# A change to a kernel

A Trainium2 kernel in raw Bass. Each change is traced through the code before it is run; then its result is given, and at the end why.

## The inputs

From the reference program:

~~~python
D_MODEL = 2048
BATCH = 1
SEQ = 256
DEPTH = 1
N_Q_HEADS = 16
N_KV_HEADS = 4
Q_GROUP = N_Q_HEADS // N_KV_HEADS
HEAD_DIM = 128
WINDOW = 128
BLOCK = 128
ATTN_WIDTH = N_Q_HEADS * HEAD_DIM
KV_WIDTH = N_KV_HEADS * HEAD_DIM
SSM_WIDTH = D_MODEL // 2
SSM_GROUP = 16
SSM_GROUPS = SSM_WIDTH // SSM_GROUP
SSM_STATE = 64
DT_MIN = 1e-3
DT_MAX = 1e-1
PEER_HEADS = 8
N_KEYS = 128
N_EXPERTS = N_KEYS * N_KEYS
PEER_QDIM = 256
PEER_HALF = PEER_QDIM // 2
PEER_TOPK = 16
PEER_TOKEN_BLOCK = 128
RMS_EPS = 1e-6
IN_WIDTH = ATTN_WIDTH + 2 * KV_WIDTH + SSM_WIDTH + 2 * D_MODEL
IN_SPLITS = (ATTN_WIDTH, ATTN_WIDTH + KV_WIDTH, ATTN_WIDTH + 2 * KV_WIDTH,
             ATTN_WIDTH + 2 * KV_WIDTH + SSM_WIDTH,
             ATTN_WIDTH + 2 * KV_WIDTH + SSM_WIDTH + D_MODEL)
MIX_WIDTH = D_MODEL
ATTN_WIDTH_2 = MIX_WIDTH // 2
REC_WIDTH = MIX_WIDTH - ATTN_WIDTH_2
N_ATTN_HEADS = 8
V_HEAD_DIM = ATTN_WIDTH_2 // N_ATTN_HEADS
QK_NOPE_DIM = 128
QK_ROPE_DIM = 64
Q_BLOCK = 128
def setup_inputs(seed=0):
    out = dict(first_inputs(seed))
    for name, value in second_inputs(seed + 1).items():
        if name != "x":
            out[name + "_2"] = value
    return out
def setup_inputs(seed=0):
    import zlib
    import numpy as np
    out = dict(_drawn_inputs(seed))
    spreads = {}
    factors = {'mix_norm_g': 3.569,
     'q_norm_g': 6.414,
     'k_norm_g': 6.442,
     'attn_sink': 3.943,
     'ssm_a_re': 64.0,
     'q_norm_g_2': 2.703,
     'k_head_norm_g_2': 2.68,
     'b_rgate_2': 6.192,
     'b_igate_2': 2.901,
     'ffn_norm_g_2': 7.547,
     'ssm_b_re': 2.902,
     'ssm_b_im': 2.893,
     'ssm_c_re': 2.805,
     'ssm_c_im': 2.923,
     'ffn_norm_g': 4.398,
     'conv_b_2': 3.257,
     'attn_out_norm_g_2': 2.903,
     'rec_out_norm_g_2': 2.909}
    for name, (base, spread) in spreads.items():
        noise = np.random.default_rng([zlib.crc32(name.encode()), seed]).standard_normal(out[name].shape)
        drawn = base * np.exp(spread * noise) if base else spread * noise
        out[name] = __import__('jax').numpy.asarray(drawn.astype(out[name].dtype))
    for name, factor in factors.items():
        out[name] = (out[name] * factor).astype(out[name].dtype)
    return out
~~~

## The kernel

This version passes the check below. Parts that the changes do not touch are left out, as marked.

~~~python
from contextlib import ExitStack
import numpy as np
import concourse.bass as bass
from concourse import mybir
F32 = mybir.dt.float32
I32 = mybir.dt.int32
U32 = mybir.dt.uint32
ALU = mybir.AluOpType
ACT = mybir.ActivationFunctionType
AX = mybir.AxisListType.X
ds = bass.ds
P = 128
T = 256
NT = T // P
D = 2048
KD = D // P
SLOTS = 8
SLOT = 2048
KS = 4
EPS = 1e-6
ROUND = 12582912.0
TWO_PI_BELOW = float(np.nextafter(np.float32(2 * np.pi), np.float32(0)))
HUGE = 1e30
NQ, NKV, HD, WINDOW = 16, 4, 128, 128
GQ = NQ // NKV
SSM_W = 1024
SSM_K = SSM_W // P
PAIRS = 4
NKEY, TOPK, PH = 128, 16, 8
UNITS = NT * PH
TOK_G = P // TOPK
GRP = P // TOK_G
RING = 8
GATHERS = 2 * UNITS * TOPK
DENSE = 32
SKIP = 32768
Q_LORA, KV_LORA, ROPE, NH2 = 512, 256, 64, 8
NOPE = 128
QKD = NOPE + ROPE
W_C = Q_LORA + KV_LORA + ROPE
REC = 1024
CONV = 4
LRU_C = 8.0
ROPE_THETA = 10000.0
PI_A, PI_B = 6.28125, 0.0019340515136718750
PI_C = float(2 * np.pi - PI_A - PI_B)
R_U, R_QKV, R_GATE, R_GLU, R_AO, R_WO, R_PQ = 0, 1, 4, 8, 10, 12, 14
R_IN2, R_MID, R_WO2, R_PQ2 = 16, 19, 20, 22
B_U, B_QKV, B_GLU, B_AO, B_WO, B_PQ = 0, 1, 8, 12, 14, 16
# ... lines 50 to 62 stand in the diff
    def add(self, ins):
        ins.then_inc(self.sem, 1)
        self.n += 1
        return self.n
    def wait(self, upto=None):
        upto = self.n if upto is None else upto
        if upto:
            self.eng.wait_ge(self.sem, upto)
    def link(self, ins):
        self.add(ins)
        self.wait()
    def clear(self):
        self.wait()
        self.eng.sem_clear(self.sem)
        self.n = 0
def down_place(u, k):
    return TOPK + (u - 1) * 2 * TOPK + 2 * k + 1 if u else k
def up_place(u, g):
    return TOPK + u * 2 * TOPK + 2 * g if u < UNITS - 1 else GATHERS - TOPK + g
def quarter_at(n):
    return min(4 + max(n - TOPK, 0) * 3 // 2, 4 * DENSE)
def turned_at(n):
    u, g = divmod(n, GRP)
    return 2 * u + g // 8 if u and g % 8 == 7 and 2 * u + g // 8 < UNITS else None
GATE_T = 8
GATE_N = P // GATE_T
GATE_AT = {101 + 2 * i: i for i in range(GATE_N)} | {136 + 2 * i: GATE_N + i for i in range(GATE_N)}
FIRST_UP = 169
# ... lines 91 to 97 stand in the diff
        def sb(name, cols, dt=F32):
            return ctx.enter_context(nc.sbuf_tensor(name, [P, cols], dt))
        def sem(name):
            return ctx.enter_context(nc.semaphore(name))
        wring = sb("wring", SLOTS * SLOT)
        big = sb("big", SLOTS * SLOT)
        xs = sb("xs", NT * D)
        hs = sb("hs", NT * D)
        ht = sb("ht", KD * T)
        sc = sb("sc", 7168)
        cn = sb("cn", 912)
        wslot = wring[:, :].rearrange("p (s c) -> p s c", s=SLOTS)
        gslot = big[:, :].rearrange("p (s c) -> p s c", s=SLOTS)
        x = xs[:, :].rearrange("p (t c) -> p t c", t=NT)
        h = hs[:, :].rearrange("p (t c) -> p t c", t=NT)
        hT = ht[:, :].rearrange("p (k n) -> p k n", k=KD)
        uT = hs[:, 0:2048].rearrange("p (k n) -> p k n", k=SSM_K)
        yT = hs[:, 2048:4096].rearrange("p (k n) -> p k n", k=SSM_K)
        proj = big[:, 0:14336].rearrange("p (t c) -> p t c", t=NT)
        C_K, C_V, C_GA, C_GB = 2048, 2560, 3072, 5120
        ident = cn[:, 0:128]
        iota_t = cn[:, 128:384]
        mask_b = cn[:, 384:386]
        mask_c = cn[:, 416:544]
        quarter = cn[:, 544:546]
        nslope = cn[:, 546:562]
        sink = cn[:, 562:578]
        nsink = cn[:, 578:594]
        ssm_d = cn[:, 594:602]
        stat = cn[:, 602:634]
        iota16 = cn[:, 128:144]
        ones_c = cn[:, 636:637]
        par = cn[:, 640:752]
        tok_mod = cn[:, 752:760]
        tok_div = cn[:, 760:776]
        col_mask = cn[:, 776:904].rearrange("p (r c) -> p r c", r=4)
        row_a = cn[:, 904:912]
        psum = [ctx.enter_context(nc.psum_tensor(f"bank{i}", [P, 512], F32)) for i in range(8)]
        dense_bank = psum[0:4]
        tb = psum[4:6]
        mb = psum[6:8]
        x_loaded = sem("x_loaded")
        small_loaded = sem("small_loaded")
        wfull = [sem(f"wfull{b}") for b in range(SLOTS)]
        wused = [sem(f"wused{b}") for b in range(SLOTS)]
# ... lines 143 to 268 left out
        gain = sc[:, 0:D]
# ... lines 270 to 277 left out
        two = lambda r: sc[:, r[0]:r[1]].rearrange("p (c n) -> p c n", c=2)
        bre_e, bim_e, z_in, z_out, zi_e, phase, whole = map(two, (rA, rB, rZI, rZ, rE, rF, rR))
        states = (two(rD), two(rD2))
        b_pad = sc[:, rBP[0]:rBP[1]].rearrange("p (d a q f c) -> p d a q f c", d=2, a=2, q=PAIRS, f=2)
        b_t = sc[:, rBT[0]:rBT[1]].rearrange("p (d a n) -> p d a n", d=2, a=2)
        q_and_d = lambda s: (s // 4 * 2 + s % 2, s // 2 % 2)
        c_t = sc[:, rCT[0]:rCT[1]].rearrange("p (d a n) -> p d a n", d=2, a=2)
        c_p = sc[:, rCP[0]:rCP[1]].rearrange("p (j d q c) -> p j d q c", j=2, d=2, q=PAIRS)
        prm = sc[:, rPR[0]:rPR[1]].rearrange("p (j n) -> p j n", j=4)
# ... lines 287 to 289 left out
        pw = [sc[0:64, i * 128:(i + 1) * 128] for i in range(14)]
        step2 = sc[0:64, 1800:1802]
        (rQK, rSQ, rGQ, rQT, rVN, rDI, rS, rPT, rSM) = cut(0, [1280, 1280, 640, 1280, 256, 512, 768, 512, 64])
        qk = sc[:, rQK[0]:rQK[1]].rearrange("p (t j c) -> p t j c", t=NT, j=GQ + 1)
        qk_sq = sc[:, rSQ[0]:rSQ[1]]
        g_qk = sc[:, rGQ[0]:rGQ[1]].rearrange("p (j c) -> p j c", j=GQ + 1)
        qkT = sc[:, rQT[0]:rQT[1]].rearrange("p (j n) -> p j n", j=GQ + 1)
        v_sb = sc[:, rVN[0]:rVN[1]].rearrange("p (t c) -> p t c", t=NT)
        dist = sc[:, rDI[0]:rDI[1]].rearrange("p (t n) -> p t n", t=NT)
        NB = 3
        prob = sc[:, rS[0]:rS[1]].rearrange("p (i n) -> p i n", i=NB)
        probT = sc[:, rPT[0]:rPT[1]].rearrange("p (i k n) -> p i k n", i=2, k=NT)
        sm = sc[:, rSM[0]:rSM[1]]
# ... lines 303 to 308 left out
        dense_w = wring[:, 0:DENSE * T].rearrange("p (r n) -> p r n", r=DENSE)
# ... lines 310 to 313 left out
        hot_a = wring[:, 9216:9216 + GATE_T * DENSE].rearrange("p (n c) -> p n c", n=GATE_T)
        (rW2, rCA, rCB, rV, rIF, rTP, rPF, rIU, rPU, rP2, rIX, rIM, rGT, rSS, rAC, rGE, rWT, rWR, rDI2, rUI, rGM, rTM,
         rSL, rBL, rDO, rON, rTR, rCH, rRW, rRC, rHT, rKF, rKU, rFL) = cut(0, [256, 256, 256, 32, 32, 32, 32, 32, 16, 32, 16, 16, 32, 8, 32, 32, 16, 128, 256, 256,
                                  256, 768, 768, 1024, 2048, 128, 128, 1, 128, 4, DENSE, DENSE, DENSE, 16])
        assert rFL[1] <= 7168
        sub = lambda r: sc[:, r[0]:r[1]]
        usub = lambda r: sc[:, r[0]:r[1]].bitcast(U32)
        d_idx, u_idx, gate_m = usub(rDI2), usub(rUI), sub(rGM)
        tok_sel = sub(rTM).rearrange("p (t a n) -> p t a n", t=NT, a=3)
# ... lines 323 to 350 left out
        th_g, rr_g, ii_g = (sc[:, 2048 * i:2048 * (i + 1)] for i in range(3))
        k3 = lambda t: t.rearrange("p (k n) -> p k n", k=8)
        sq_g = big[:, 8832:10880]
        par_rows = sc[0:80, 6144:6272]
# ... lines 355 to 357 left out
        kn2 = sc[:, 0:2048].rearrange("p (t h c) -> p t h c", t=NT, h=NH2)
        krh = sc[:, 2048:3072].rearrange("p (t h c) -> p t h c", t=NT, h=NH2)
        qr2 = sc[:, 3072:4096].rearrange("p (t h c) -> p t h c", t=NT, h=NH2)
        qk2_sq = big[:, 1664:1664 + 3072]
        rope_t = big[:, 1664:1664 + 1024].rearrange("p (i t h c) -> p i t h c", i=2, t=NT, h=NH2)
        heads = (sc[:, 4096:6144], big[:, 1664:3712])
# ... lines 364 to 370 left out
        prob2 = (sc[:, 6144:6144 + W_S], sc[:, 6656:6656 + W_S])
# ... lines 372 to 380 left out
        w_ukv = a["w_ukv_2"][0].rearrange("(k p) n -> p k n", p=P)
        w_out2 = a["w_out_2"][0].rearrange("(k p) n -> p k n", p=P)
        w_in = a["w_in"][0].rearrange("(k p) n -> p k n", p=P)
        w_ao = a["w_attn_o"][0].rearrange("(k p) n -> p k n", p=P)
        w_ga = a["glu_w_a"][0].rearrange("(k p) n -> p k n", p=P)
        w_gb = a["glu_w_b"][0].rearrange("(k p) n -> p k n", p=P)
        w_out = a["w_out"][0].rearrange("(k p) n -> p k n", p=P)
        block = ctx.enter_context(nc.Block())
        @block.sync
        def _(sp):
            def fill(b, src, r):
                if not (isinstance(r, int) and r == 0):
                    sp.wait_ge(wused[b], uses(b, r))
                n = src.shape[1] * src.shape[2]
                dst = wslot[:, b, 0:n].rearrange("p (k n) -> p k n", k=src.shape[1])
                sp.dma_start(dst, src).then_inc(wfull[b], 16)
            def fill_round(w, r, col):
                for b in range(SLOTS):
                    k = (b % 4) * KS
                    fill(b, w[:, k:k + KS, ds(col + (b // 4) * 512, 512)], r)
            for t in range(NT):
                sp.dma_start(x[:, t, :], a["x"][0, t * P:(t + 1) * P, :]).then_inc(x_loaded, 16)
            fill_round(w_in, R_U, 3072)
            with sp.Fori(0, 3) as i:
                fill_round(w_in, i + R_QKV, i * 1024)
            with sp.Fori(0, 4) as i:
                fill_round(w_in, i + R_GATE, i * 1024 + 4096)
            with sp.Fori(0, 2) as i:
                for b in range(SLOTS):
                    w = w_ga if b % 4 < 2 else w_gb
                    k = (b % 2) * KS
                    fill(b, w[:, k:k + KS, ds(i * 1024 + (b // 4) * 512, 512)], i + R_GLU)
            with sp.Fori(0, 2) as i:
                fill_round(w_ao, i + R_AO, i * 1024)
            with sp.Fori(0, 2) as i:
                fill_round(w_out, i + R_WO, i * 1024)
            def query_weights(r_pq, w):
                for i in range(CHUNKS):
                    b, r = query_slot(i, r_pq)
                    sp.wait_ge(wused[b], r)
                    sp.dma_start(wslot[:, b, :], w[i]).then_inc(wfull[b], 16)
            query_weights(R_PQ, a["peer_w_query"])
            def dense_experts(layer, r_pq, down_t, up_t):
                sp.wait_ge(pop_dve, 5 * layer + 5)
                for r in range(DENSE):
# ... lines 426 to 432 stand in the diff
                for m in range(DENSE):
                    b, n = m % 2, layer * DENSE + m
                    if m < 2:
                        sp.wait_ge(sdn_used, (layer + 1) * DENSE)
                    else:
                        sp.wait_ge(sup_used, n - 1)
                    for j in range(4):
                        c, r = divmod(4 * m + j, DENSE)
                        key = sp.value_load(dense_u[0:1, r:r + 1], min_val=0, max_val=NKEY - 1)
                        sp.dma_start(sup[:, b, j, :], up_t[c][ds(key, 1)].rearrange("r p c -> (r p) c")).then_inc(
                            sup_full[b], 16)
                sp.wait_ge(sup_used, DENSE * (layer + 1))
            dense_experts(0, R_PQ, a["dense_down"], a["dense_up"])
            for r in range(3):
                for b in range(SLOTS):
                    k, g = (b % 4) * KS, b // 4
                    lo, hi = ((0, 512), (512, W_C))[g] if r == 0 else (W_C + (2 * r - 2 + g) * 512,
                                                                     W_C + (2 * r - 1 + g) * 512)
                    fill(b, w_in2[:, k:k + KS, lo:hi], R_IN2 + r)
            for b in range(3):
# ... lines 453 to 459 stand in the diff
                    k = k0 + (b % 2) * KS
                    fill(b, w_out2[:, k:k + KS, (b // 2) * 512:(b // 2 + 1) * 512], R_WO2 + r)
            query_weights(R_PQ2, a["peer_w_q_2"])
            dense_experts(1, R_PQ2, a["dense_down_2"], a["dense_up_2"])
            sp.wait_ge(x_dense, 16)
            sp.wait_ge(x_rows, 48)
            sp.dma_start(out[0, 0:P, :], x[:, 0, :]).then_inc(out_done, 16)
            for j in range(4):
                sp.wait_ge(x_rows, 48 + 4 * (j + 1))
                sp.dma_start(out[0, P + 32 * j:P + 32 * j + 32, :],
                             x[32 * j:32 * j + 32, 1, :]).then_inc(out_done, 16)
            sp.wait_ge(out_done, 16 * 5)
        @block.gpsimd
        def _(pool):
            st = Steps(pool, pls)
            st.add(pool.memset(ident, 0.0))
            st.add(pool.memset(cn[:, 384:546], 0.0))
            st.add(pool.memset(big[:, 16128:16384], 0.0))
            st.add(pool.memset(ones_c, 1.0))
            st.wait()
            st.add(pool.affine_select(out=ident, in_=ident, compare_op=ALU.not_equal, fill=1.0, base=0,
                                      pattern=[[-1, P]], channel_multiplier=1))
            st.link(pool.iota(iota_t, pattern=[[1, T]], base=0, channel_multiplier=0,
                             allow_small_or_imprecise_dtypes=True))
            for half in range(2):
                rows = slice(64 * half, 64 * half + 64)
                st.link(pool.memset(mask_b[rows, half:half + 1], 1.0))
                of_half = mask_c[rows, :].rearrange("p (q f c) -> p q f c", q=PAIRS, f=2)[:, :, half, :]
                st.link(pool.memset(of_half, 1.0))
            st.add(pool.memset(quarter[:, 1:2], 0.25))
            for i in range(NQ):
                st.add(pool.memset(nslope[:, i:i + 1], -float(2.0 ** (-8.0 * (i + 1) / NQ))))
            st.wait()
            pool.sem_inc(consts_ready, 1)
            with pool.Fori(0, SSM_K) as k:
                pool.wait_ge(bc_loaded, k * BC + BC)
                pool.wait_ge(bt_done, k + 1)
                for d in range(2):
                    for part in range(2):
                        pool.tensor_tensor(
                            b_pad[:, d, part], b_st[:, part, d].unsqueeze(2).broadcast_to([P, PAIRS, 2, 16]),
                            mask_b.unsqueeze(1).unsqueeze(3).broadcast_to([P, PAIRS, 2, 16]),
                            ALU.mult).then_inc(bpad_ready, 1)
            pool.wait_ge(y_evac, SSM_K + 1)
            st.link(pool.iota(dist, pattern=[[P, NT], [-1, T]], base=0, channel_multiplier=1,
# ... lines 505 to 511 left out
            def slot_free(layer, m):
# ... lines 513 to 519 left out
                if m < TOPK:
                    pool.wait_ge(dots_done, layer * UNITS * TOPK + m + 1)
                elif m >= GATHERS - TOPK:
                    pool.wait_ge(up_used, layer * UNITS * GRP + m - (GATHERS - TOPK) + (UNITS - 1) * GRP + 1)
                elif (m - TOPK) % 2 == 0:
                    pool.wait_ge(up_used, layer * UNITS * GRP + (m - TOPK) // 2 + 1)
                else:
                    pool.wait_ge(dots_done, layer * UNITS * TOPK + TOPK + (m - TOPK) // 2 + 1)
# ... lines 528 to 542 left out
            def gathers(layer, down, up):
                base = layer * UNITS
                for u in range(UNITS + 1):
                    for k in range(TOPK):
# ... lines 547 to 551 left out
                        if u < UNITS:
                            if k == 0:
                                pool.wait_ge(stage_ready, base + u + 1)
                            i = u * TOPK + k
# ... lines 556 to 573 left out
        def _(pe):
            def dense_slot(b, r, lhs, used, kt=KD, w_cols=512):
# ... lines 576 to 579 left out
                pe.wait_ge(wfull[b], uses(b, r) * 16 + 16)
# ... lines 581 to 586 left out
                mm.then_inc(wused[b], 1)
            def dense_slot_T(b, r, rhs, used):
# ... lines 589 to 591 left out
                pe.wait_ge(wfull[b], uses(b, r) * 16 + 16)
# ... lines 593 to 598 left out
                mm.then_inc(wused[b], 1)
# ... lines 600 to 681 left out
            def glu_part(b, r, used, kk):
# ... lines 683 to 691 left out
                if kk == KS - 1:
                    mm.then_inc(wused[b], 1)
# ... lines 694 to 774 left out
            def list_product(layer):
                pe.wait_ge(pop_dve, 5 * layer + 4)
                pe.matmul(tb[1][:, P:P + DENSE], ones_m, sub(rHT), start=True, stop=True).then_inc(pop_pe, 1)
            def turn_early(n):
                pe.wait_ge(spread_ready, n + 1)
                pe.matmul(tb[0][:, 256:256 + GRP], sub(rCA)[:, 0:P], tok_div, start=True, stop=True).then_inc(turned, 1)
            def query_chunk(layer, r_pq, b_pq, i):
                b, r = query_slot(i, r_pq)
                pe.wait_ge(pair_evac[i % 4 // 2], 2 * b_pq + (2 * (i // 4) + i % 2 - 1 if i >= 4 else 0))
                pe.wait_ge(wfull[b], 16 * r + 16)
                for part in range(4):
# ... lines 786 to 788 left out
                    if part == 3:
                        mm.then_inc(wused[b], 1)
# ... lines 791 to 808 left out
            def peer_scores(layer, r_pq, b_pq):
                transpose_tiles(h, h_ready, 2 + 4 * layer)
                pe.wait_ge(tb_evac, batches[0])
                for i in range(CHUNKS):
                    query_chunk(layer, r_pq, b_pq, i)
                key_scores(layer, b_pq, CHUNKS - 1)
                pe.wait_ge(sk_evac, CHUNKS * (layer + 1))
            def down_quarter(layer, i):
                r, part = divmod(i, 4)
                bank = dense_out[r // 2 % 2]
                if part == 0:
                    pe.wait_ge(sdn_full[r % 2], 16 * (layer * (DENSE // 2) + r // 2 + 1))
                    if r % 2 == 0 and r >= 4:
                        pe.wait_ge(dd_evac, layer * (DENSE // 2) + r // 2 - 1)
# ... lines 823 to 827 left out
            def up_part(layer, i):
                c, r = divmod(i, DENSE)
                m = i // 4
                if i == 0:
                    pe.wait_ge(dd_evac, (layer + 1) * (DENSE // 2))
# ... lines 833 to 835 left out
                if r % 4 == 0:
                    pe.wait_ge(sup_full[m % 2], 64 * (layer * (DENSE // 2) + m // 2 + 1))
                for t in range(NT):
                    mm = pe.matmul(dense_out[t][:, :], dense_w[:, r, t * P:(t + 1) * P], sup[:, m % 2, r % 4, :],
                                   start=(r == 0), stop=(r == DENSE - 1))
                if r % 4 == 3:
                    mm.then_inc(sup_used, 1)
            def turn_indices(n):
                pe.wait_ge(spread_ready, n + 1)
                pe.matmul(turn_bank[:, 0:GRP], sub(rCA)[:, 0:P], tok_div, start=True, stop=True).then_inc(turned, 1)
# ... lines 846 to 848 left out
            def turn_selections(layer, t):
# ... lines 850 to 852 left out
                for j in range(3):
                    tr = pe.transpose(gate_bank[:, j * P:(j + 1) * P], tok_sel[:, t, j, :], ident)
                tr.then_inc(sel_done, 1)
            def dense_gates(layer, hb):
                n, bank = layer * NT * GATE_N + hb, dense_out[hb // 2 % 2]
                pe.wait_ge(hot_ready, 2 * n + 2)
                if hb == 0:
                    pe.wait_ge(dd_evac, (layer + 1) * (DENSE // 2))
# ... lines 861 to 929 left out
            for b in range(SLOTS):
                dense_slot(b, R_IN2, hT, 2 * B_IN2, w_cols=512 if b < 4 else W_C - 512)
            for b in range(SLOTS):
                dense_slot_T(b, R_IN2 + 1, hT, 2 * (B_IN2 + 1))
            for b in range(SLOTS):
                if b == 4:
                    lru_gates()
                dense_slot_T(b, R_IN2 + 2, hT, 2 * (B_IN2 + 2))
# ... lines 938 to 948 left out
            for b in range(7):
                pair = b % 2
                pe.wait_ge(pair_evac[pair], 2 * (B_UQ + b // 2))
                pe.wait_ge(wfull[b], 16 * (uses(b, R_MID) + 1))
# ... lines 953 to 957 left out
                mm.then_inc(wused[b], 1)
            pe.sem_inc(wused[7], 1)
# ... lines 960 to 1016 left out
        def _(act):
# ... lines 1018 to 1063 left out
            for g in range(2):
                act.wait_ge(wused[4 * g + 3], R_U + 1)
# ... lines 1066 to 1069 left out
            def dense_evac(r, g, dest, col, n=512):
                act.wait_ge(wused[4 * g + 3], uses(4 * g + 3, r) + 1)
# ... lines 1072 to 1114 left out
            def attention_head(j, g, r, used):
# ... lines 1116 to 1143 left out
                act.wait_ge(wused[4 * g + 3], r + 1)
# ... lines 1145 to 1152 left out
            def peer_soft(u, b):
                act.wait_ge(topk_v, u + 1)
                act.activation(sub(rGT)[:, b * TOPK:(b + 1) * TOPK], sub(rTP)[:, b * TOPK:(b + 1) * TOPK], ACT.Exp,
                               bias=sub(rSS)[:, b:b + 1], accum_out=sub(rSS)[:, 2 + b:3 + b]).then_inc(topk_e, 1)
            def peer_head(layer, g, keys, r_pq, gain_after):
# ... lines 1158 to 1167 left out
                for i in range(CHUNKS):
                    b, r = query_slot(i, r_pq)
                    act.wait_ge(wused[b], r + 1)
# ... lines 1171 to 1179 left out
            def dense_gelu(layer, p):
                act.wait_ge(sdn_used, layer * DENSE + 2 * p + 2)
                act.activation(dense_w[:, 2 * p:2 * p + 2, :].rearrange("p r n -> p (r n)"), dense_out[p % 2][:, :],
                               ACT.Gelu).then_inc(dd_evac, 1)
            def second_one_hots(layer, hb):
# ... lines 1185 to 1190 left out
                i2, gate, minus = ([row[:, c + i:c + i + 1] for i in range(GATE_T)]
                                   for row in (selT[:, t, 1], selT[:, t, 2], tok_sel[:, t, 0]))
# ... lines 1193 to 1204 left out
            def row_gelu(n, b):
                act.wait_ge(dots_done, (n + 1) * TOPK)
                act.activation(sub(rGE)[:, b * TOPK:(b + 1) * TOPK], sub(rAC)[:, b * TOPK:(b + 1) * TOPK],
                               ACT.Gelu).then_inc(gelu_ready, 1)
            def peer_units(layer):
                base = layer * UNITS
                for u in range(UNITS):
                    for k in range(TOPK):
                        n, ahead = u * TOPK + k, 2 * u + k // 8
# ... lines 1214 to 1249 left out
            for g in range(2):
                n = 512 if g == 0 else W_C - 512
                dense_evac(R_IN2, g, c2, g * 512, n)
            act.wait_ge(c_msq, 1)
            act.activation(stat[:, 20:24], stat[:, 16:20], ACT.Sqrt).then_inc(c_rms, 1)
            def evac_T(r, g, dst):
                act.wait_ge(wused[4 * g + 3], uses(4 * g + 3, r) + 1)
# ... lines 1257 to 1260 left out
            evac_T(R_IN2 + 1, 0, xrT)
            evac_T(R_IN2 + 1, 1, xrT)
            evac_T(R_IN2 + 2, 0, ygT)
# ... lines 1264 to 1277 left out
            evac_T(R_IN2 + 2, 1, ygT)
# ... lines 1279 to 1292 left out
            def up_evac(b):
                act.wait_ge(wused[b], uses(b, R_MID) + 1)
# ... lines 1295 to 1344 left out
        def _(v):
# ... lines 1346 to 1367 left out
            bcast = lambda i: step2.unsqueeze(2).broadcast_to([64, 2, 64])
# ... lines 1369 to 1409 left out
            def ssm_tile(k):
# ... lines 1411 to 1413 left out
                v.tensor_tensor(c_t.rearrange("p d a n -> p (d a) n"),
                                mb[0][:, :].rearrange("p (j n) -> p j n", j=4),
                                mask_c.unsqueeze(1).broadcast_to([P, 4, P]), ALU.mult).then_inc(ct_evac, 1)
                v.wait_ge(ct_evac, k + 1)
                f = [prm[:, 2 + j, :].rearrange("p (d n) -> p d n", d=2)[:, :, ds(k * 4, 4)]
                     .unsqueeze(3).broadcast_to([P, 2, PAIRS, 32]) for j in range(2)]
                c = [c_t[:, :, j, :].rearrange("p d (q c) -> p d q c", q=PAIRS) for j in range(2)]
                t4 = [sc[:, r[0] + 256 * j:r[0] + 256 * (j + 1)] for r in (rA, rB) for j in range(2)]
# ... lines 1422 to 1431 left out
                for s in range(8):
                    q, d = q_and_d(s)
                    zr_e = states[s % 2]
                    both = lambda t: t.unsqueeze(1).broadcast_to([P, 2, T])
                    e = direction(rot[:, s % 2], d)
                    radius = prm[:, 0, ds(k * 4 + (d * 32 + q), 1)].broadcast_to([P, T])
# ... lines 1438 to 1471 left out
            st.add(v.tensor_reduce(tok_mod, ident.rearrange("p (g i) -> p i g", i=TOK_G), AX, ALU.add))
            st.add(v.tensor_reduce(tok_div, ident.rearrange("p (g i) -> p g i", i=TOK_G), AX, ALU.add))
            st.add(v.tensor_reduce(row_a, ident.rearrange("p (i k) -> p i k", k=TOPK), AX, ALU.add))
# ... lines 1475 to 1491 left out
            def attention_head(j, g, r, used):
# ... lines 1493 to 1497 left out
                st.link(v.tensor_reduce(sm[:, 0:10], qk_sq.rearrange("p (r c) -> p r c", c=HD), AX, ALU.add))
# ... lines 1499 to 1501 left out
                st.link(v.tensor_tensor(rows, rows, sm[:, 30:40].unsqueeze(2).broadcast_to([P, 10, HD]), ALU.mult))
                v.tensor_tensor(qk, qk, g_qk.unsqueeze(1).broadcast_to([P, NT, GQ + 1, HD]),
                                ALU.mult).then_inc(qk_ready, 1)
                def logits(u):
# ... lines 1506 to 1511 left out
                    st.link(v.tensor_reduce(sm[:, 40:41], prob[:, u % NB, :], AX, ALU.max, negate=True))
# ... lines 1513 to 1521 left out
                for u in range(UA):
                    if u >= 2:
                        take_o(u - 2)
                    if u == 4:
                        v.wait_ge(wused[4 * g + 1], r + 1)
# ... lines 1527 to 1547 left out
            with v.Fori(0, 2) as i:
                for g in range(2):
                    v.wait_ge(wused[4 * g + 3], i + R_AO + 1)
# ... lines 1551 to 1562 left out
            def add_to_x(r):
                with v.Fori(0, 2) as i:
                    for g in range(2):
                        v.wait_ge(wused[4 * g + 3], i + r + 1)
# ... lines 1567 to 1573 left out
            def choose_keys(layer, u, s):
                val, iu = sub(rV), usub(rIU)
                src, alt = kscore[:, u * 256 + s * P:u * 256 + (s + 1) * P], sub(rW2)[:, s * P:(s + 1) * P]
# ... lines 1577 to 1584 left out
            def square_scores(layer, part):
                some = slice(4 * part, 4 * part + 4)
                v.wait_ge(sk_evac, CHUNKS * layer + 4 * part + 4)
                for t in range(NT):
                    ins = v.scalar_tensor_tensor(squares[:, t, some], first_scores[:, t, some], 0.0,
                                                 first_scores[:, t, some], ALU.max, ALU.mult)
                ins.then_inc(pop_dve, 1)
            def rank_keys(layer):
                rank, col = sub(rRC)[:, 0:1], sub(rRC)[:, 1:2]
                more, tied = sub(rCA)[:, 0:P], sub(rCA)[:, P:2 * P]
                v.wait_ge(pop_pe, 3 * layer + 1)
                v.tensor_copy(pop, tb[0][:, 0:P]).then_inc(pop_dve, 1)
                v.wait_ge(pop_pe, 3 * layer + 2)
                st.link(v.tensor_copy(col, tb[1][:, 0:1]))
                st.add(v.tensor_scalar(more, pop, col, None, ALU.is_gt))
                st.link(v.scalar_tensor_tensor(tied, pop, col, below, ALU.is_equal, ALU.mult))
                st.link(v.tensor_tensor(more, more, tied, ALU.add))
                st.link(v.tensor_reduce(rank, more, AX, ALU.add))
                v.tensor_scalar(sub(rHT), iota_t[:, 0:DENSE], rank, chan, ALU.is_equal, ALU.mult).then_inc(pop_dve, 1)
            def list_keys(layer):
                v.wait_ge(pop_pe, 3 * layer + 3)
                st.add(v.tensor_copy(dense_keys, tb[1][:, P:P + DENSE]))
                st.link(v.tensor_copy(dense_u, tb[1][:, P:P + DENSE]))
                v.sem_inc(pop_dve, 1)
            def choose_pairs(u):
                val, cand = sub(rV), sub(rCA)
                b = u % 2
                c3 = cand.rearrange("p (a b) -> p a b", a=TOPK)
                st.link(v.tensor_tensor(c3, val[:, 0:16].unsqueeze(2).broadcast_to([P, 16, 16]),
                                        val[:, 16:32].unsqueeze(1).broadcast_to([P, 16, 16]), ALU.add))
                top = sub(rTP)[:, b * TOPK:(b + 1) * TOPK]
                pos = usub(rPU)
                st.link(v.max(top[:, 0:8], cand))
                st.add(v.max_index(pos[:, 0:8], top[:, 0:8], cand))
                st.link(v.match_replace(sub(rCB), top[:, 0:8], cand, -HUGE))
                st.link(v.max(top[:, 8:16], sub(rCB)))
                v.tensor_scalar(sub(rSS)[:, b:b + 1], top[:, 0:1], -1.0, None, ALU.mult).then_inc(topk_v, 1)
                st.link(v.max_index(pos[:, 8:16], top[:, 8:16], sub(rCB)))
            def decode(unit, u):
                b, t, hd = u % 2, u // PH, u % PH
                iu, p2, pos = usub(rIU), usub(rP2), usub(rPU)
                cols = slice(hd * TOPK, (hd + 1) * TOPK)
                mine = slice(u * TOPK, (u + 1) * TOPK)
                st.add(v.tensor_scalar(p2[:, 0:16], pos, 4, None, ALU.logical_shift_right))
# ... lines 1629 to 1642 stand in the diff
                st.link(v.tensor_tensor(match, tok_sel[:, t, 0, cols].unsqueeze(2).broadcast_to([P, TOPK, DENSE]),
                                        dense_keys.unsqueeze(1).broadcast_to([P, TOPK, DENSE]), ALU.is_equal))
                st.link(v.tensor_reduce(sub(rFL), match, AX, ALU.max))
                st.link(v.scalar_tensor_tensor(sub(rIM), sub(rFL), float(SKIP), sub(rIX), ALU.mult, ALU.add))
                v.tensor_copy(d_idx[:, mine], sub(rIM)).then_inc(stage_ready, 1)
                v.tensor_tensor(sub(rCA)[:, 0:P].rearrange("p (i k) -> p i k", i=TOK_G),
                                sub(rIM).unsqueeze(1).broadcast_to([P, TOK_G, TOPK]),
                                tok_mod.unsqueeze(2).broadcast_to([P, TOK_G, TOPK]),
                                ALU.mult).then_inc(spread_ready, 1)
                v.wait_ge(topk_e, unit + 1)
                st.link(v.reciprocal(sub(rSS)[:, 4 + b:5 + b], sub(rSS)[:, 2 + b:3 + b]))
                gate = tok_sel[:, t, 2, cols]
                st.link(v.tensor_scalar(gate, sub(rGT)[:, b * TOPK:(b + 1) * TOPK], sub(rSS)[:, 4 + b:5 + b], None,
                                        ALU.mult))
                st.link(v.tensor_scalar(sub(rFL), sub(rFL), -1.0, 1.0, ALU.mult, ALU.add))
                st.link(v.tensor_tensor(gate_m[:, mine], sub(rFL), gate, ALU.mult))
            def collect(unit, u):
                v.wait_ge(turned, unit + 1)
                rows = tb[0][:, 256:256 + GRP] if u < 2 else turn_bank[:, 0:GRP]
                v.tensor_copy(u_idx[:, u * GRP:(u + 1) * GRP], rows).then_inc(stage_t_ready, 1)
            def row_dot(layer, u, k):
                m, n = down_place(u, k), (layer * UNITS + u) * TOPK + k
                if n:
                    v.wait_ge(dots_done, n)
                v.wait_ge(row_full[m % RING], 16 * (layer * (GATHERS // RING) + m // RING + 1))
                i = u % 2 * TOPK + k
                v.tensor_tensor_reduce(dot_out, gslot[:, m % RING, :], h[:, u // PH, :], 1.0, 0.0, ALU.mult, ALU.add,
                                       sub(rAC)[:, i:i + 1]).then_inc(dots_done, 1)
            def spread_weights(n, u):
                b = u % 2
                v.wait_ge(gelu_ready, n + 1)
                st.link(v.tensor_tensor(sub(rWT), gate_m[:, u * TOPK:(u + 1) * TOPK],
                                        sub(rGE)[:, b * TOPK:(b + 1) * TOPK], ALU.mult))
                v.tensor_tensor(sub(rWR).rearrange("p (i k) -> p i k", i=TOK_G),
                                sub(rWT).unsqueeze(1).broadcast_to([P, TOK_G, TOPK]),
                                tok_mod.unsqueeze(2).broadcast_to([P, TOK_G, TOPK]),
                                ALU.mult).then_inc(wrep_ready, 1)
            def weight_blocks(n, u):
                if n >= 2:
                    v.wait_ge(up_used, (n - 1) * GRP)
                v.wait_ge(v_done, n + 1)
                v.tensor_tensor(
                    w_blocks[:, u % 2].rearrange("p (q r) c -> p q r c", q=4),
                    turn_bank[:, GRP:2 * GRP].rearrange("p (q r) -> p q r", q=4).unsqueeze(3)
                    .broadcast_to([P, 4, 4, 32]),
                    col_mask.unsqueeze(1).broadcast_to([P, 4, 4, 32]), ALU.mult).then_inc(stat_ready, 1)
# ... lines 1689 to 1696 left out
            def add_dense(layer, c):
                v.wait_ge(sup_used, layer * DENSE + (c + 1) * (DENSE // 4))
# ... lines 1699 to 1703 left out
            def take_selections(layer, t):
                v.wait_ge(sel_done, layer * NT + t + 1)
                v.tensor_scalar(tok_sel[:, t, 0, :], gate_bank[:, 2 * P:3 * P], -1.0, None, ALU.mult).then_inc(sel_ready, 1)
                v.tensor_copy(selT[:, t].rearrange("p a n -> p (a n)"), gate_bank[:, 0:3 * P]).then_inc(sel_ready, 1)
            def first_one_hots(layer, hb):
# ... lines 1709 to 1714 left out
                v.tensor_tensor(hot_a, selT[:, t, 0, c:c + GATE_T].unsqueeze(2).broadcast_to([P, GATE_T, DENSE]),
                                dense_keys.unsqueeze(1).broadcast_to([P, GATE_T, DENSE]),
                                ALU.is_equal).then_inc(hot_ready, 1)
            def take_gates(layer, b):
                v.wait_ge(gate_done, layer * GRP + b + 1)
                if b == 0:
                    v.wait_ge(dd_evac, (layer + 1) * (DENSE // 2))
                w = dense_w[:, :, b * 16:(b + 1) * 16]
                v.tensor_tensor(w, gate_bank[:, 0:16 * DENSE].rearrange("p (n r) -> p r n", r=DENSE), w,
                                ALU.mult).then_inc(gate_evac, 1)
            def peer_units(layer):
# ... lines 1726 to 1740 left out
                for u in range(UNITS + 1):
                    for k in range(TOPK):
                        n = u * TOPK + k
# ... lines 1744 to 1770 left out
                        for c in range(4):
                            if up_part_at(n - 1) < DENSE * (c + 1) <= up_part_at(n):
# ... lines 1773 to 1814 left out
            for g in range(2):
                v.wait_ge(pair_evac[g], 2 * B_IN2 + 2)
            junk = big[:, 12928:13440]
            for t in range(NT):
                for g, (lo, hi) in enumerate(((0, Q_LORA), (Q_LORA, Q_LORA + KV_LORA))):
                    n = hi - lo
                    st.link(v.tensor_tensor_reduce(junk[:, 0:n], c2[:, t, lo:hi], c2[:, t, lo:hi], 1.0, 0.0,
                                                   ALU.mult, ALU.add, stat[:, 12 + 2 * t + g:13 + 2 * t + g]))
                    ins = v.tensor_scalar(stat[:, 16 + 2 * t + g:17 + 2 * t + g],
                                          stat[:, 12 + 2 * t + g:13 + 2 * t + g], 1.0 / n, EPS, ALU.mult, ALU.add)
                    if t == 1 and g == 1:
                        ins.then_inc(c_msq, 1)
                    else:
                        st.link(ins)
            v.wait_ge(c_rms, 1)
            st.link(v.reciprocal(stat[:, 12:16], stat[:, 20:24]))
            for t in range(NT):
                for g, (lo, hi) in enumerate(((0, Q_LORA), (Q_LORA, Q_LORA + KV_LORA))):
                    st.add(v.scalar_tensor_tensor(c2[:, t, lo:hi], c2[:, t, lo:hi],
                                                  stat[:, 12 + 2 * t + g:13 + 2 * t + g], (g_cq, g_ckv)[g],
                                                  ALU.mult, ALU.mult))
            st.wait()
            v.sem_inc(c_ready, 1)
            for g in range(2):
                v.wait_ge(pair_evac[g], 2 * B_IN2 + 4)
            for k in range(8):
                st.add(v.tensor_scalar(xcT[:, k, :], xrT[:, k, :], conv_w[:, 24 + k:25 + k], conv_b[:, k:k + 1],
                                       ALU.mult, ALU.add))
            for j in (2, 1, 0):
                back = CONV - 1 - j
                for k in range(8):
                    st.wait(st.n - 7)
                    st.add(v.scalar_tensor_tensor(xcT[:, k, back:T], xrT[:, k, 0:T - back],
                                                  conv_w[:, 8 * j + k:8 * j + k + 1], xcT[:, k, back:T],
                                                  ALU.mult, ALU.add))
            st.wait()
            v.sem_inc(xc_ready, 1)
            v.wait_ge(lru_act, 16)
            st.link(v.tensor_tensor(sq_g, rr_g, rr_g, ALU.mult))
            v.scalar_tensor_tensor(th_g, sq_g, 1.0, th_g, ALU.add, ALU.mult).then_inc(lru_dve, 1)
            st.link(v.tensor_tensor(ii_g, ii_g, hs[:, 2048:4096], ALU.mult))
            v.wait_ge(lru_act, 17)
            st.link(v.tensor_tensor(ii_g, ii_g, th_g, ALU.mult))
            for k in range(8):
                st.add(v.tensor_tensor_scan(k3(th_g)[:, k, :], k3(rr_g)[:, k, :], k3(ii_g)[:, k, :], 0.0,
# ... lines 1860 to 1866 stand in the diff
                v.wait_ge(sq_ready, n + 1)
                v.tensor_tensor(k3(xT), k3(xT), g_mix[:, 8 - 8 * n:16 - 8 * n].unsqueeze(2).broadcast_to([P, 8, T]),
                                ALU.mult).then_inc(mixed_ready, 1)
            def branch_mean(n):
                v.wait_ge(sums_done, 2 * n + 1)
                v.tensor_scalar(stat[:, 24 + 2 * n:26 + 2 * n], mb[0][:, 0:2], 1.0 / REC, EPS, ALU.mult,
                                ALU.add).then_inc(sums_done, 1)
            def branch_rs(n):
                v.wait_ge(branch_rms, n + 1)
                st.link(v.reciprocal(stat[:, 24 + 2 * n:26 + 2 * n], stat[:, 28 + 2 * n:30 + 2 * n]))
            def branch_to_x(n, c):
                v.wait_ge(wused[2 * c + 1], uses(2 * c + 1, R_WO2) + n + 1)
                for t in range(NT):
                    xc = x[:, t, c * 512:(c + 1) * 512]
                    v.scalar_tensor_tensor(xc, dense_bank[2 * (c % 2) + t][:, :],
                                           stat[:, 24 + 2 * n + t:25 + 2 * n + t], xc, ALU.mult,
                                           ALU.add).then_inc(pair_evac[c % 2], 1)
            gain_branch(recT, rec_sq, 0)
            v.wait_ge(pair_evac[0], 2 * B_WO2)
            v.wait_ge(pair_evac[1], 2 * B_WO2)
            branch_mean(0)
            q2f = big[:, 5760:8832]
            rope_k = c2[:, :, Q_LORA + KV_LORA:W_C]
            st.add(v.tensor_tensor(krr, rope_k, rope_k, ALU.mult))
            st.link(v.tensor_tensor(krg, rope_k, g_kh[:, NOPE:QKD].unsqueeze(1).broadcast_to([P, NT, ROPE]), ALU.mult))
            st.link(v.tensor_tensor(qk2_sq, q2f, q2f, ALU.mult))
            st.link(v.tensor_reduce(msq2[:, 0:16], qk2_sq.rearrange("p (r c) -> p r c", c=QKD), AX, ALU.add))
            kn_raw = kv2[:, :, :, 0:NOPE]
            sq4 = qk2_sq[:, 0:2048].rearrange("p (t h c) -> p t h c", t=NT, h=NH2)
            st.link(v.tensor_tensor(sq4, kn_raw, kn_raw, ALU.mult))
            st.add(v.tensor_reduce(msq2[:, 16:32], qk2_sq[:, 0:2048].rearrange("p (r c) -> p r c", c=NOPE), AX,
                                   ALU.add))
            st.link(v.tensor_reduce(msq2[:, 32:34], krr, AX, ALU.add))
            mk = msq2[:, 16:32].rearrange("p (t h) -> p t h", t=NT)
            st.link(v.tensor_tensor(mk, mk, msq2[:, 32:34].unsqueeze(2).broadcast_to([P, NT, NH2]), ALU.add))
            v.tensor_scalar(msq2[:, 0:32], msq2[:, 0:32], 1.0 / QKD, EPS, ALU.mult, ALU.add).then_inc(qk2_msq, 1)
            v.wait_ge(qk2_rms, 1)
            st.add(v.tensor_scalar(g_qh, g_qh, float(QKD ** -0.5), None, ALU.mult))
            st.link(v.reciprocal(rs2, rms2))
            q_rows = q2.rearrange("p t h c -> p (t h) c")
            st.link(v.tensor_tensor(q_rows, q_rows, rs2[:, 0:16].unsqueeze(2).broadcast_to([P, 16, QKD]), ALU.mult))
            kn_rows = kn2.rearrange("p t h c -> p (t h) c")
            kn_src = kn_raw.rearrange("p t h c -> p (t h) c")
            st.link(v.tensor_tensor(kn_rows, kn_src, rs2[:, 16:32].unsqueeze(2).broadcast_to([P, 16, NOPE]), ALU.mult))
            st.add(v.tensor_tensor(q_rows, q_rows, g_qh.unsqueeze(1).broadcast_to([P, 16, QKD]), ALU.mult))
            st.link(v.tensor_tensor(kn_rows, kn_rows, g_kh[:, 0:NOPE].unsqueeze(1).broadcast_to([P, 16, NOPE]),
# ... lines 1913 to 1917 left out
            sin4, cos4 = (trig[:, i].unsqueeze(2).broadcast_to([P, NT, NH2, half]) for i in range(2))
# ... lines 1919 to 1929 left out
            v.tensor_tensor(krh, krr.unsqueeze(2).broadcast_to([P, NT, NH2, ROPE]),
                            rs2[:, 16:32].rearrange("p (t h) -> p t h", t=NT).unsqueeze(3)
                            .broadcast_to([P, NT, NH2, ROPE]), ALU.mult).then_inc(qk2_ready, 1)
# ... lines 1933 to 1938 left out
            with v.Fori(0, NH2 // 2) as i2:
                for e in range(2):
# ... lines 1941 to 1943 left out
                    for t, (lo, hi) in enumerate(tile_keys):
                        ins = v.tensor_reduce(att[e][0][:, t:t + 1], prob2[e][:, lo:hi], AX, ALU.max, negate=True)
# ... lines 1946 to 1996 left out
~~~

## The check

Each version is built for the chip and then run in the instruction-level simulator with its race detector on. The run must end, and the outputs must be finite and agree with the reference within bounds. A version can fail by a data race, a semaphore race, a deadlock, NaN or inf, wrong values, a read of memory that it has not written, or a refusal by the build. The simulator fills memory that was never written with NaN and refuses most reads of bytes that still belong to an earlier tile.

## Change 1, to the kernel above

~~~diff
--- before.py
+++ after.py
@@ -50,13 +50,13 @@
 B_IN2, B_UQ, B_WO2, B_PQ2 = 20, 23, 27, 31
 BC = 128
 CHUNKS = 2 * PH
-QUERY_SLOTS = (0, 1, 2, 3, 6, 7)
-MORE_USES = (1, 1, 1, 1, -2, -2, 0, 0)
+QUERY_SLOTS = (0, 1, 2, 3)
+MORE_USES = (2, 2, 2, 2, -2, -2, -2, -2)
 def uses(b, r):
     return r + MORE_USES[b] if isinstance(r, int) and r >= R_IN2 else r
 def query_slot(i, r_pq):
-    b = QUERY_SLOTS[i % 6]
-    return b, uses(b, r_pq) + i // 6
+    b = QUERY_SLOTS[i % 4]
+    return b, uses(b, r_pq) + i // 4
 class Steps:
     def __init__(self, eng, sem):
         self.eng, self.sem, self.n = eng, sem, 0
@@ -91,7 +91,7 @@
 def gate_batch_at(n):
     return GATE_AT.get(n)
 def up_part_at(n):
-    return min(max(n - FIRST_UP, 0) * 3 // 2, 4 * DENSE)
+    return min(max(n - FIRST_UP, 0) * 4 // 3, 4 * DENSE)
 def two_blocks(nc, a, out):
     ctx = ExitStack()
     with ctx:
@@ -426,7 +426,7 @@
                     b, n = r % 2, layer * DENSE + r
                     key = sp.value_load(dense_u[0:1, r:r + 1], min_val=0, max_val=NKEY - 1)
                     if r < 2:
-                        sp.wait_ge(wused[6 + b], r_pq + 2)
+                        sp.wait_ge(wused[6 + b], uses(6 + b, r_pq))
                     else:
                         sp.wait_ge(sdn_used, n - 1)
                     sp.dma_start(sdn[:, b, :], down_t[ds(key, 1)].rearrange("r p c -> (r p) c")).then_inc(sdn_full[b], 16)
@@ -453,7 +453,7 @@
                 fill(b, w_uq[:, :, b * 512:(b + 1) * 512], R_MID)
             for b in range(4):
                 fill(3 + b, w_ukv[:, :, b * 512:(b + 1) * 512], R_MID)
-            sp.wait_ge(wused[7], R_MID)
+            sp.wait_ge(wused[7], uses(7, R_MID))
             sp.sem_inc(wfull[7], 16)
             for r, k0 in ((0, 8), (1, 0)):
                 for b in range(SLOTS):
@@ -1629,14 +1629,14 @@
                 st.add(v.tensor_scalar(p2[:, 16:32], pos, 15, None, ALU.bitwise_and))
                 st.link(v.tensor_copy(sub(rIF), iu))
                 st.link(v.tensor_copy(sub(rPF), p2))
-                for s in range(2):
-                    hot = sub((rW2, rCB)[s]).rearrange("p (a b) -> p a b", a=TOPK)
-                    st.link(v.tensor_tensor(
-                        hot, sub(rPF)[:, 16 * s:16 * s + 16].unsqueeze(2).broadcast_to([P, 16, 16]),
-                        iota16.unsqueeze(1).broadcast_to([P, 16, 16]), ALU.is_equal))
-                    st.link(v.tensor_tensor(
-                        hot, hot, sub(rIF)[:, 16 * s:16 * s + 16].unsqueeze(1).broadcast_to([P, 16, 16]), ALU.mult))
-                    st.link(v.tensor_reduce(tok_sel[:, t, s, cols], hot, AX, ALU.add))
+                hot = sc[:, rW2[0]:rCA[1]].rearrange("p (a b) -> p a b", a=2 * TOPK)
+                st.link(v.tensor_tensor(hot, sub(rPF).unsqueeze(2).broadcast_to([P, 2 * TOPK, 16]),
+                                        iota16.unsqueeze(1).broadcast_to([P, 2 * TOPK, 16]), ALU.is_equal))
+                hot = hot.rearrange("p (s a) b -> p s a b", s=2)
+                st.link(v.tensor_tensor(
+                    hot, hot, sub(rIF).rearrange("p (s b) -> p s b", s=2).unsqueeze(2).broadcast_to([P, 2, TOPK, 16]),
+                    ALU.mult))
+                st.link(v.tensor_reduce(tok_sel[:, t, 0:2, cols], hot, AX, ALU.add))
                 st.link(v.scalar_tensor_tensor(sub(rIX), tok_sel[:, t, 0, cols], float(NKEY), tok_sel[:, t, 1, cols],
                                                ALU.mult, ALU.add))
                 match = sc[:, rW2[0]:rCA[1]].rearrange("p (k r) -> p k r", k=TOPK)
@@ -1860,7 +1860,7 @@
                                             ALU.mult, ALU.add))
             st.wait()
             v.wait_ge(lru_act, 18)
-            v.wait_ge(wused[7], R_IN2 + 3)
+            v.wait_ge(wused[7], uses(7, R_IN2 + 3))
             st.link(v.tensor_tensor(recT, th_g, big[:, 3712:5760], ALU.mult))
             def gain_branch(xT, sq, n):
                 v.tensor_tensor(sq, xT, xT, ALU.mult).then_inc(sq_ready, 1)
~~~

### Trace

1. Hunks in order.
 - `QUERY_SLOTS` shrinks to slots 0-3, `MORE_USES` becomes `(2,2,2,2,-2,-2,-2,-2)`, and `query_slot` divides by 4. These touch the `wfull`/`wused` counts.
 - `up_part_at` goes from 3/2 to 4/3 parts per step (PE up products, DVE `add_dense`).
 - The `sdn` fill waits for `uses(6 + b, r_pq)` instead of `r_pq + 2`.
 - The SP wait before `sem_inc(wfull[7], 16)` becomes `uses(7, R_MID)`.
 - `decode` builds one 512-column one-hot in `rW2..rCA` instead of two in `rW2` and `rCB`.
 - The DVE wait before `recT` becomes `uses(7, R_IN2 + 3)`.

2. Slot counts, first layer. Rounds 0 to 13 fill every slot once each, so each `wused` reaches 14. `query_slot(i, 14)` gives b = i % 4 and r = 14 + i//4. Chunk 0 uses slot 0 and waits for 14. Chunk 7 uses slot 3 and waits for 15. Chunk 15 uses slot 3 and waits for 17. PE waits `wfull[b] >= 16 * r + 16`: 240 for chunk 0, the 15th fill. The last, 288, is the 18th. ACT waits `wused[b] >= r + 1`, at most 18. Each slot 0-3 gains four uses, and slots 4-7 gain none.

3. Does the second layer count the same? Against `R_IN2 = 16`, slots 0-3 stand at 18 = 16+2, and slots 4-7 at 14 = 16-2. `fill(6, ..., R_IN2)` waits for 14, and PE waits `wfull[6] >= 240`, its 15th fill. Slot 0 waits for 18 and then 304, the 19th. After three IN2 rounds slot 7 stands at 17. The SP wait is `uses(7, 19) = 17`, and the DVE wait is also 17. With `sp.sem_inc(wfull[7], 16)` and `pe.sem_inc(wused[7], 1)` slot 7 reaches 18, which is `uses(7, R_WO2)`. After two WO2 rounds slots 0-3 stand at 24 = `uses(b, 22)` and slots 4-7 at 20. The query fills wait for 24 to 27. All agree.

4. Does another wait still hold an old literal? Printed waits at or beyond `R_IN2` use `uses`: `dense_evac`, `evac_T`, `up_evac`, `branch_to_x`, and the MID loop on PE. `add_to_x` and `attention_head` use raw counts only for rounds below 14, where `uses` returns r. No printed literal remains stale.

5. Query banks with four slots: the `pair_evac` wait in `query_chunk` is indexed by i % 4 and is untouched. Chunk i+4 is loaded only after `wused[b]` shows that chunk i was read. The semaphore increment rides on `mm`, the last matmul. The Trainium skill's PSUM page states that an increment attached to the engine instruction fires on completion, so the refill cannot overtake the read.

6. `sdn` hunk. In layer 0 the wait is `uses(6, 14) = 14`, and in layer 1 `uses(6, 22) = 20`; both are slot 6's full count. The old value 16 would never arrive in layer 0, so the change is needed. Nothing reads query weights in slots 6 and 7 now. Can `dense_w`, which covers slots 0-3, be written too early? `list_keys` increments `pop_dve` after the products that follow the scores, and the printed PE path ends with `pe.wait_ge(sk_evac, CHUNKS * (layer + 1))`. SP holds at `pop_dve >= 5 * layer + 5`, and the gelu writes depend on the down products fed from there. The exact placement of `sdn` is on a left-out line; the wait names slots 6 and 7.

7. `decode`, shapes. `cut` lists `rW2`, `rCA`, `rCB` as 256 each in order, so `rW2[0]:rCA[1]` is 512 columns = 32 × 16. `sub(rPF)` has 32 columns, broadcast to [P,32,16]. `rIF` has 32 columns, seen as [P,2,16], then [P,2,1,16], broadcast to [P,2,16,16]. Row s*16+a takes `PF[16s+a]` compared with b, then times `IF[16s+b]`, the same as the old loop. The reduction gives [P,2,16], and `tok_sel[:, t, 0:2, cols]` has that shape with strides 128 and 1. All operands are SBUF on VectorE, starting at partition 0. Values are legal and equal to the old ones.

8. `decode`, lifetimes. `rCA` holds `cand`: its last readers are the first `max_index` and `match_replace`, and the latter is linked, so `st.wait` covers both. `rCA` also holds the spread indices that PE reads in `turn_early` and `turn_indices`. Could the new hot write beat the previous unit's PE read? `choose_pairs` already writes all of `c3`, which is `rCA`, before `decode` of the same unit, so that earlier write carries the same hazard; `collect` waits `turned >= unit + 1`, after which the DVE may write. Where `collect` is called stands on left-out lines. `match` then rewrites the same 512 columns after the linked reduce. The second `max_index` reads `rCB`, which the new code does not touch. Every hot step is linked, as the VectorE page of the Trainium skill requires for a same-engine read after write.

9. `up_part_at`. With FIRST_UP = 169: n = 193 gives 24*4//3 = 32, n = 217 gives 64, n = 241 gives 96, n = 265 gives 128, and n = 255 only 114. The old rate gave 129, capped to 128, at 255. Is n = 265 reached? DVE runs `for u in range(UNITS + 1)`, so n goes to 271, and `for c in range(4)` sits at the same depth as `n = u * TOPK + k`, so `add_dense(3)` is issued at u = 16, k = 9. PE's step loop is left out; it must do the last unit's up rows after unit 15, which suggests the same range.

10. Do the ends of c line up between engines? `add_dense(0)` waits `sup_used >= 8`, which PE part 31 supplies at n = 192; part 32 comes at n = 193. So no step crosses a c boundary, and PE needs DVE only from the step of the same n there. SP's `sup` loads wait only on `sdn_used` and `sup_used`.

11. Remaining question: `add_dense(3)` now falls inside u = 16, where the last rows of tile 1 complete. If row sums are added to `x` in those steps, before n = 265, their order with `add_dense(3)` matters: a wait there for the full count of `x_dense` would block, and with no wait or drain at all between the two adds they would race. The row-adding lines (1689 to 1696, 1744 to 1770, 1773 on) are left out, so this stays open. SP's output is safe, since `sp.wait_ge(x_dense, 16)` precedes the first store.

12. Weighing. The slot counts, the reused one-hot region and the shapes close on printed lines. The riskiest new access is the hot write over `rCA`, closed by the linked `match_replace` and by `c3` already filling that region in the same unit. The open risk is the later tail of the up products, with a deadlock first and a race second if row adds come earlier. No printed line shows it. The forecast is a pass, with moderate confidence.

Verdict before the run: it passes the check (chance of passing: 66 in 100).

### Result

The version passed the check. It also gave the right result on a Trainium2 chip.

## Why change 1 passed

A near version deadlocked:

~~~text
DeadlockException: Deadlock detected!
simulate(): machine quiescent with 46 timeline(s) still parked — deadlock:
  core 0 I-15064: parked on SemWait { wait: SyncWait { sync_type: semaphore, id: 249, ant_name: Some("branch_squared"), wait_mode: sem_ge_imm, wait_value: Some(1), wait_reg: None }, receive_overhead_ns: 29 }
  core 0 I-20221: parked on SemWait { wait: SyncWait { sync_type: semaphore, id: 250, ant_name: Some("branch_sums"), wait_mode: sem_ge_imm, wait_value: Some(2), wait_reg: None }, receive_overhead_ns: 8 }
[cut]
~~~

From that version to this one:

~~~diff
--- before.py
+++ after.py
@@ -454,5 +454,5 @@
             for b in range(4):
                 fill(3 + b, w_ukv[:, :, b * 512:(b + 1) * 512], R_MID)
-            sp.wait_ge(wused[7], R_MID)
+            sp.wait_ge(wused[7], uses(7, R_MID))
             sp.sem_inc(wfull[7], 16)
             for r, k0 in ((0, 8), (1, 0)):
@@ -1861,5 +1861,5 @@
             st.wait()
             v.wait_ge(lru_act, 18)
-            v.wait_ge(wused[7], R_IN2 + 3)
+            v.wait_ge(wused[7], uses(7, R_IN2 + 3))
             st.link(v.tensor_tensor(recT, th_g, big[:, 3712:5760], ALU.mult))
             def gain_branch(xT, sq, n):
~~~

The easiest place to break is slot 7's use count. Dropping slots 6 and 7 from `QUERY_SLOTS` takes away two uses per layer, and `MORE_USES` records this as -2. Slot 7 is filled 14 times in the first layer, then three more times in the `R_IN2` rounds, so `wused[7]` stands at 17. The waits `uses(7, R_MID)` and `uses(7, R_IN2 + 3)` both give 19 - 2 = 17 and are met.

The near version kept the literals, both 19. After those three rounds only `pe.sem_inc(wused[7], 1)` is left, which reaches at most 18. The next real use is the first `R_WO2` fill, which SP issues only after its own wait for 19. So SP never passes, and the DVE never reaches `gain_branch`, whose `then_inc(sq_ready, 1)` comes after `recT`.

The message's parked waits, `branch_squared` >= 1 and `branch_sums` >= 2, are likely `sq_ready` and `sums_done`, downstream of that stalled DVE wait. The printed part of the message shows neither blamed wait. In the kernel before the change the literals held because slot 7's entry in `MORE_USES` was 0.

The rule, that a wait must not ask for more increments than arrive without it, comes from the code.

The trace in hindsight. The forecast was right. Step 3 decided it: it counted slot 7 to 17 and matched both `uses(7, ...)` waits, then to 18 after `pe.sem_inc`. Step 4 looked for stale literals, which is the near version's fault. Step 12 nevertheless ranked the one-hot write over `rCA` as the riskiest place and did not name slot 7.



Steps 6, 8, 9 and 11 leaned on left-out lines: the `sdn` placement, the `collect` calls, the PE step loop and the row adds. The result settles the doubt of step 11 for this version: the later tail of up products neither deadlocked nor gave wrong values in the simulator, and the chip run gave the right result.

To carry over. When a change alters how often a ring slot is used, recount every wait on that slot's semaphore, literal ones on other engines included, against the increments that can arrive before that wait is passed.
